# Relative-position bias tables and the value-cache layout moved from on-device construction to host preparation

A Trainium2 kernel in Tile, reviewed for correctness before it was run.

## The reference

~~~python
import math
import jax, jax.numpy as jnp
from jax import lax
import numpy as np
D_MODEL = 2048
BATCH = 1
SEQ = 256
DEPTH = 2
DEC_BATCH = 8
DEC_SEQ = 8
PAST_LEN = 1024
PAGE_SIZE = 128
H_A = 4
DK_A = 128
DV_A = 256
W_A = H_A * DV_A
RET_CHUNK = 128
ROPE_BASE = 10000.0
N_POOL_GROUPS = 4
W_B = 1024
GW_B = W_B // N_POOL_GROUPS
POOL_WINDOWS = (2, 4, 8, 16)
POOL_BUF = 15
H_C = 16
KV_C = 4
G_C = H_C // KV_C
HD_C = 64
W_C = H_C * HD_C
WINDOW = 128
ATT_BLOCK = 128
NUM_BUCKETS = 32
MAX_DISTANCE = 128
SPLITS = (H_A * DK_A, H_A * DK_A, W_A, W_A,
          W_B, W_B,
          H_C * HD_C, KV_C * HD_C, KV_C * HD_C, W_C,
          D_MODEL, D_MODEL, D_MODEL)
N_IN = 13824
LN_EPS = 1e-5
RMS_EPS = 1e-6
kernel_name = 'hybrid_retention_pool_swa_deepnorm_step'
def layer_norm(x, g, b):
    xf = x.astype(jnp.float32)
    mu = jnp.mean(xf, -1, keepdims=True)
    var = jnp.mean(jnp.square(xf - mu), -1, keepdims=True)
    return ((xf - mu) * lax.rsqrt(var + LN_EPS) * g.astype(jnp.float32) + b.astype(jnp.float32)).astype(x.dtype)
def rotary(x, pos):
    half = x.shape[-1] // 2
    inv = ROPE_BASE ** (-jnp.arange(half, dtype=jnp.float32) / half)
    ang = pos[:, None] * inv[None, :]
    cos = jnp.cos(ang)[None, :, None, :]
    sin = jnp.sin(ang)[None, :, None, :]
    x1, x2 = x[..., :half], x[..., half:]
    return jnp.concatenate([x1 * cos - x2 * sin, x1 * sin + x2 * cos], -1)
def retention(q, k, v, s0, pos0):
    B, T = q.shape[0], q.shape[1]
    C = min(RET_CHUNK, T)
    n = T // C
    pos = pos0 + jnp.arange(T, dtype=jnp.float32)
    q = rotary(q, pos)
    k = rotary(k, pos) * (DK_A ** -0.5)
    lg = jnp.log1p(-jnp.exp2(-5.0 - jnp.arange(H_A, dtype=jnp.float32)))
    idx = jnp.arange(C, dtype=jnp.float32)
    diff = idx[:, None] - idx[None, :]
    dmask = jnp.where(diff >= 0, jnp.exp(lg[:, None, None] * jnp.maximum(diff, 0.0)), 0.0)
    q_decay = jnp.exp(lg[None, :] * (idx[:, None] + 1.0))[None, :, :, None]
    k_decay = jnp.exp(lg[None, :] * (C - 1.0 - idx[:, None]))[None, :, :, None]
    chunk_decay = jnp.exp(lg * C)[None, :, None, None]
    def to_chunks(a):
        return a.reshape(B, n, C, *a.shape[2:]).swapaxes(0, 1)
    def step(s, inp):
        qc, kc, vc = inp
        sc = jnp.einsum('bihd,bjhd->bhij', qc, kc) * dmask
        o = jnp.einsum('bhij,bjhv->bihv', sc, vc) + jnp.einsum('bihd,bhdv->bihv', qc, s) * q_decay
        s = s * chunk_decay + jnp.einsum('bjhd,bjhv->bhdv', kc * k_decay, vc)
        return s, o
    s, o = lax.scan(step, s0, (to_chunks(q), to_chunks(k), to_chunks(v)))
    o = o.swapaxes(0, 1).reshape(B, T, H_A, DV_A)
    return o, s
def multi_scale_pool(u_ext, pos0, T):
    c = jnp.cumsum(u_ext, axis=1)
    c = jnp.concatenate([jnp.zeros_like(c[:, :1]), c], axis=1)
    pos = pos0 + jnp.arange(T)
    end = c[:, POOL_BUF + 1:]
    outs = []
    for g, w in enumerate(POOL_WINDOWS):
        lo, hi = g * GW_B, (g + 1) * GW_B
        start = c[:, POOL_BUF + 1 - w: POOL_BUF + 1 - w + T, lo:hi]
        cnt = jnp.minimum(pos + 1, w).astype(jnp.float32)
        outs.append((end[:, :, lo:hi] - start) / cnt[None, :, None])
    return jnp.concatenate(outs, -1) - u_ext[:, POOL_BUF:]
def t5_bucket(dist):
    max_exact = NUM_BUCKETS // 2
    d = dist.astype(jnp.float32)
    large = max_exact + (jnp.log(jnp.maximum(d, 1.0) / max_exact) / math.log(MAX_DISTANCE / max_exact)
                         * (NUM_BUCKETS - max_exact)).astype(jnp.int32)
    large = jnp.minimum(large, NUM_BUCKETS - 1)
    return jnp.where(dist < max_exact, dist, large)
def window_attention(q, k_ext, v_ext, pos0, sinks, rel_bias):
    B, T = q.shape[0], q.shape[1]
    bq = min(ATT_BLOCK, T)
    nb = T // bq
    span = bq + WINDOW
    kidx = (jnp.arange(nb) * bq)[:, None] + jnp.arange(span)[None, :]
    kb = k_ext[:, kidx]
    vb = v_ext[:, kidx]
    qb = q.reshape(B, nb, bq, KV_C, G_C, HD_C)
    s = jnp.einsum('bnqkgd,bnskd->bnkgqs', qb, kb).astype(jnp.float32) * (HD_C ** -0.5)
    dist = jnp.arange(bq)[:, None] + WINDOW - jnp.arange(span)[None, :]
    bias = rel_bias.astype(jnp.float32)[t5_bucket(jnp.maximum(dist, 0))]
    bias = bias.transpose(2, 0, 1).reshape(KV_C, G_C, bq, span)
    kpos = pos0 - WINDOW + kidx
    valid = ((dist >= 0) & (dist < WINDOW))[None] & (kpos >= 0)[:, None, :]
    s = jnp.where(valid[None, :, None, None], s + bias, jnp.finfo(jnp.float32).min)
    sink = sinks.astype(jnp.float32).reshape(KV_C, G_C)[None, None, :, :, None, None]
    m = jnp.maximum(jnp.max(s, -1, keepdims=True), sink)
    p = jnp.exp(s - m)
    p = p / (jnp.sum(p, -1, keepdims=True) + jnp.exp(sink - m))
    o = jnp.einsum('bnkgqs,bnskd->bnqkgd', p.astype(vb.dtype), vb)
    return o.reshape(B, T, W_C)
def mixer_layer(x, pos0, s_ret, win_k, win_v, pool_buf, w_in, w_ret_o, w_pool_map, pool_scale,
                w_pool_o, sinks, w_att_o, w_out, ln_g, ln_b, rel_bias, alpha):
    B, T, _ = x.shape
    dt = x.dtype
    f32 = jnp.float32
    h = x @ w_in
    offs = [int(o) for o in np.cumsum(SPLITS)[:-1]]
    qa, ka, va, ga, ub, gb, qc, kc, vc, gc, ma, mb, mc = jnp.split(h, offs, axis=-1)
    oa, s_new = retention(qa.reshape(B, T, H_A, DK_A).astype(f32), ka.reshape(B, T, H_A, DK_A).astype(f32),
                          va.reshape(B, T, H_A, DV_A).astype(f32), s_ret.astype(f32), pos0)
    oa = oa * lax.rsqrt(jnp.mean(oa * oa, -1, keepdims=True) + RMS_EPS)
    ya = (oa.reshape(B, T, W_A).astype(dt) * jax.nn.silu(ga)) @ w_ret_o
    u_ext = jnp.concatenate([pool_buf.astype(dt), ub], axis=1)
    p = multi_scale_pool(u_ext.astype(f32), pos0, T)
    p = jnp.einsum('btgc,gcd->btgd', p.reshape(B, T, N_POOL_GROUPS, GW_B), w_pool_map.astype(f32))
    p = p.reshape(B, T, W_B) * pool_scale.astype(f32)
    yb = (p.astype(dt) * jax.nn.silu(gb)) @ w_pool_o
    k_ext = jnp.concatenate([win_k.astype(dt), kc.reshape(B, T, KV_C, HD_C)], axis=1)
    v_ext = jnp.concatenate([win_v.astype(dt), vc.reshape(B, T, KV_C, HD_C)], axis=1)
    oc = window_attention(qc.reshape(B, T, H_C, HD_C), k_ext, v_ext, pos0, sinks, rel_bias)
    yc = (oc.astype(dt) * jax.nn.silu(gc)) @ w_att_o
    merged = jax.nn.sigmoid(ma) * ya + jax.nn.sigmoid(mb) * yb + jax.nn.sigmoid(mc) * yc
    y = merged @ w_out
    x_new = layer_norm(alpha * x + y, ln_g, ln_b)
    return x_new, s_new.astype(dt), k_ext[:, -WINDOW:], v_ext[:, -WINDOW:], u_ext[:, -POOL_BUF:]
def setup_inputs(seed: int = 0) -> dict:
    key = jax.random.key(seed)
    ks = jax.random.split(key, 20)
    beta = (8.0 * DEPTH) ** -0.25
    nrm = lambda k, shape: jax.random.normal(k, shape, dtype=jnp.float32)
    win = min(WINDOW, PAST_LEN)
    return {
        'x_prompt': nrm(ks[0], (BATCH, SEQ, D_MODEL)),
        'x_sample': nrm(ks[1], (DEC_BATCH, DEC_SEQ, D_MODEL)),
        'state_ret': nrm(ks[2], (DEPTH, DEC_BATCH, H_A, DK_A, DV_A)),
        'cache_win_k': nrm(ks[3], (DEPTH, DEC_BATCH, win, KV_C, HD_C)),
        'cache_win_v': nrm(ks[4], (DEPTH, DEC_BATCH, win, KV_C, HD_C)),
        'state_pool': nrm(ks[5], (DEPTH, DEC_BATCH, POOL_BUF, W_B)),
        'w_in': nrm(ks[6], (DEPTH, D_MODEL, N_IN)) * D_MODEL ** -0.5,
        'w_ret_o': nrm(ks[7], (DEPTH, W_A, D_MODEL)) * (W_A ** -0.5 * beta),
        'w_pool_map': nrm(ks[8], (DEPTH, N_POOL_GROUPS, GW_B, GW_B)) * GW_B ** -0.5,
        'pool_scale': 1.0 + 0.1 * nrm(ks[9], (DEPTH, W_B)),
        'w_pool_o': nrm(ks[10], (DEPTH, W_B, D_MODEL)) * (W_B ** -0.5 * beta),
        'attn_sinks': 0.5 * nrm(ks[11], (DEPTH, H_C)),
        'w_att_o': nrm(ks[12], (DEPTH, W_C, D_MODEL)) * (W_C ** -0.5 * beta),
        'w_out': nrm(ks[13], (DEPTH, D_MODEL, D_MODEL)) * (D_MODEL ** -0.5 * beta),
        'ln_g': 1.0 + 0.02 * nrm(ks[14], (DEPTH, D_MODEL)),
        'ln_b': 0.02 * nrm(ks[15], (DEPTH, D_MODEL)),
        'rel_bias': 0.5 * nrm(ks[16], (NUM_BUCKETS, H_C)),
    }
def reference(x_prompt, x_sample, state_ret, cache_win_k, cache_win_v, state_pool, w_in, w_ret_o,
              w_pool_map, pool_scale, w_pool_o, attn_sinks, w_att_o, w_out, ln_g, ln_b, rel_bias):
    alpha = (2.0 * DEPTH) ** 0.25
    dt = x_prompt.dtype
    bp = x_prompt.shape[0]
    zero_ret = jnp.zeros((bp, H_A, DK_A, DV_A), dt)
    zero_win = jnp.zeros((bp, WINDOW, KV_C, HD_C), dt)
    zero_pool = jnp.zeros((bp, POOL_BUF, W_B), dt)
    xp, xs = x_prompt, x_sample
    ret_p, ret_s, kp_l, ks_l, vp_l, vs_l, pp_l, ps_l = [], [], [], [], [], [], [], []
    for l in range(DEPTH):
        xp, r1, k1, v1, p1 = mixer_layer(xp, 0, zero_ret, zero_win, zero_win, zero_pool,
                                         w_in[l], w_ret_o[l], w_pool_map[l], pool_scale[l], w_pool_o[l],
                                         attn_sinks[l], w_att_o[l], w_out[l], ln_g[l], ln_b[l], rel_bias, alpha)
        xs, r2, k2, v2, p2 = mixer_layer(xs, PAST_LEN, state_ret[l], cache_win_k[l], cache_win_v[l], state_pool[l],
                                         w_in[l], w_ret_o[l], w_pool_map[l], pool_scale[l], w_pool_o[l],
                                         attn_sinks[l], w_att_o[l], w_out[l], ln_g[l], ln_b[l], rel_bias, alpha)
        ret_p.append(r1); ret_s.append(r2)
        kp_l.append(k1); ks_l.append(k2)
        vp_l.append(v1); vs_l.append(v2)
        pp_l.append(p1); ps_l.append(p2)
    return (xp, xs, jnp.stack(ret_p), jnp.stack(ret_s), jnp.stack(kp_l), jnp.stack(ks_l),
            jnp.stack(vp_l), jnp.stack(vs_l), jnp.stack(pp_l), jnp.stack(ps_l))
_drawn_inputs = setup_inputs
def setup_inputs(seed=0):
    import zlib
    import numpy as np
    out = dict(_drawn_inputs(seed))
    spreads = {}
    factors = {'pool_scale': 7.844, 'attn_sinks': 27.709, 'w_att_o': 3.17, 'rel_bias': 8.0}
    for name, (base, spread) in spreads.items():
        noise = np.random.default_rng([zlib.crc32(name.encode()), seed]).standard_normal(out[name].shape)
        drawn = base * np.exp(spread * noise) if base else spread * noise
        out[name] = __import__('jax').numpy.asarray(drawn.astype(out[name].dtype))
    for name, factor in factors.items():
        out[name] = (out[name] * factor).astype(out[name].dtype)
    return out
~~~

## The kernel before

This version passed the check below.

Parts that the change does not touch are left out, as marked.

~~~python
import math
from collections import deque
from contextlib import ExitStack
import numpy as np
import concourse.bass as bass
import concourse.tile as tile
from concourse import mybir
from concourse.masks import make_identity
F32 = mybir.dt.float32
F32R = mybir.dt.float32r
AF = mybir.ActivationFunctionType
ALU = mybir.AluOpType
AX = mybir.AxisListType
D = 2048
DEPTH = 2
NP = 256
NB, NT = 8, 8
T = NP + NB * NT
PAST = 1024
HA, DK, DV = 4, 128, 256
POOL_BUF = 15
POOL_W = (2, 4, 8, 16)
EXT = POOL_BUF + NP
HW = POOL_BUF + NT
EXTW = EXT + NB * HW
BUCKET_START = list(range(17)) + [19, 21, 24, 27, 31, 35, 40, 46, 52, 59, 67, 77, 87, 99, 113]
NEG = -3.0e38
ROW = 128 * 384
ALPHA = (2.0 * DEPTH) ** 0.25
LN_EPS, RMS_EPS = 1e-5, 1e-6
SPLITS = (512, 512, 1024, 1024, 1024, 1024, 1024, 256, 256, 1024, 2048, 2048, 2048)
NAMES = ("qa", "ka", "va", "ga", "ub", "gb", "qc", "kc", "vc", "gc", "ma", "mb", "mc")
OFF = dict(zip(NAMES, np.concatenate([[0], np.cumsum(SPLITS)[:-1]]).tolist()))
CHUNK_US, SLACK_US, LATE_US = 3.26, 3.0, 1.0
CH = 8
def att_rows(t):
    p, g = divmod(t, 4)
    lo, hi = (2 * p) * 4 + g, (2 * p + 1) * 4 + g
    return np.concatenate([np.arange(lo * 64, lo * 64 + 64), np.arange(hi * 64, hi * 64 + 64)])
def n_k(kind):
    return {"ya": 8, "yb": 8, "yc": 8, "pm": 2}.get(kind, 16)
def layer_groups():
    g = [[("kc", 0), ("vc", 0), ("qc", 0), ("qc", 1)]]
    g += [[("qc", t)] for t in (2, 3)]
    g += [[("kc", 1)], [("vc", 1)]] + [[("qc", t)] for t in (4, 5, 6, 7)]
    late = [("ub", i) for i in range(8)]
    for h in range(HA):
        late += [("qa", h), ("ka", h), ("va", 2 * h), ("va", 2 * h + 1)]
    for i, job in enumerate(late):
        g.append([job])
        if i in (4, 6, 8, 10):
# ... lines 52 to 64 left out
NBLK = len(layer_blocks())
NCHUNK = DEPTH * NBLK // CH
assert NBLK % CH == 0
def free(ap):
    return math.prod(ap.shape[1:])
class Job:
    __slots__ = ("kind", "i", "ps", "left", "w")
    def __init__(self, kind, i):
        self.kind, self.i, self.ps, self.left = kind, i, None, n_k(kind)
class Step:
    def __init__(self, ctx, tc, io):
        self.tc, self.nc, self.io = tc, tc.nc, io
        pool = lambda n, b, **kw: ctx.enter_context(tc.tile_pool(name=n, bufs=b, **kw))
        self.cp = pool("const", 1)
        self.gp = pool("gran", 24)
        self.mp = pool("mid", 13)
        self.np = pool("mini", 6)
        self.sp = pool("small", 8)
        self.wp = pool("w", 4)
        self.hp = pool("wh", 3)
        self.lp = pool("wl", 3)
        self.pd = pool("psd", 3, space=bass.MemoryType.PSUM)
        self.pp = pool("psp", 5, space=bass.MemoryType.PSUM)
        self.dp = pool("dram", 1, space=bass.MemoryType.DRAM)
        self.raw, self.H, self.L = {}, {}, {}
        self.busy = {"a": 0.0, "v": 0.0, "p": 0.0}
        self.lanes = {"att": deque(), "ret0": deque(), "ret1": deque()}
        self.misc = []
    def g(self, shape, dt=F32, name="g"):
        return self.gp.tile(shape, dt, tag="g", name=name)
    def m(self, shape, dt=F32, name="m"):
        return self.mp.tile(shape, dt, tag="m", name=name)
    def n(self, shape, dt=F32, name="n"):
        return self.np.tile(shape, dt, tag="n", name=name)
    def s(self, n, name="s"):
        return self.sp.tile([128, n], F32, tag="s", name=name)
    def p(self, shape, dt=F32, name="p"):
        return self.pp.tile(shape, dt, tag="p", name=name)
    def const(self, name, shape, src=None, eng=None):
        t = self.cp.tile(shape, F32, tag=name, name=name)
        if src is not None:
            (eng or self.nc.gpsimd).dma_start(out=t, in_=src)
        return t
    def load(self, c, parts=((0, CH),)):
        if c < NCHUNK:
            if c not in self.raw:
                t = self.wp.tile([128, CH, 128], F32, tag="w", name="w")
                self.raw[c] = t
            for i, j in parts:
                self.nc.sync.dma_start(out=self.raw[c][:, i:j], in_=self.io["w"][c, :, i:j])
    def split_h(self, c, parts=((0, CH),)):
        if c < NCHUNK:
            if c not in self.H:
                h = self.hp.tile([128, CH, 128], F32R, tag="h", name="h")
# ... lines 119 to 121 left out
    def split_l(self, c, parts=((0, CH),)):
        if c < NCHUNK:
            if c not in self.L:
                lo = self.lp.tile([128, CH, 128], F32R, tag="l", name="l")
                self.L[c] = lo
            eng = None
            if c > 8 and self.busy["v"] > 0.5 and self.busy["p"] < 0:
                eng = self.nc.gpsimd
            for i, j in parts:
                self.tt(self.L[c][:, i:j], self.raw[c][:, i:j], self.H[c][:, i:j].bitcast(F32), ALU.subtract, eng)
# ... lines 132 to 138 left out
    def tt(self, out, a, b, op, eng=None):
        if eng is None:
            self.busy["v"] += 0.15 + free(out) / 960.0
        else:
            self.busy["p"] += 0.15 + free(out) / 380.0
        (eng or self.nc.vector).tensor_tensor(out=out, in0=a, in1=b, op=op)
    def stt(self, out, a, s, b, op0, op1):
        self.busy["v"] += 0.15 + free(out) / 960.0
        self.nc.vector.scalar_tensor_tensor(out=out, in0=a, scalar=s, in1=b, op0=op0, op1=op1)
    def ts(self, out, a, s1, s2=None, op0=ALU.mult, op1=ALU.add):
        self.busy["v"] += 0.15 + free(out) / 1500.0
        if s2 is None:
            self.nc.vector.tensor_scalar(out=out, in0=a, scalar1=s1, scalar2=None, op0=op0)
        else:
            self.nc.vector.tensor_scalar(out=out, in0=a, scalar1=s1, scalar2=s2, op0=op0, op1=op1)
    def mm(self, out, lhsT, rhs, start=True, stop=True):
        self.nc.tensor.matmul(out, lhsT=lhsT, rhs=rhs, start=start, stop=stop)
    def add_mm(self, out, lhsT, rhs):
        self.nc.tensor.matmul(out, lhsT=lhsT, rhs=rhs, start=False, stop=True, skip_group_check=True)
    def tr(self, out, in_):
        n = in_.shape[0]
        ident = self.ident_r if in_.dtype == F32R else self.ident
        self.nc.tensor.transpose(out, in_, ident[:n, :n])
    def hl(self, h, lo, src):
        self.copy(h, src)
        self.tt(lo, src, h.bitcast(F32), ALU.subtract)
    def rsqrt(self, y, v, t):
        self.busy["v"] += 0.8
        self.nc.vector.reciprocal(out=y, in_=t)
        self.stt(t, y, -0.5, y, ALU.mult, ALU.mult)
        self.tt(t, t, v, ALU.mult)
        self.stt(y, t, 1.5, y, ALU.add, ALU.mult)
    def sums(self, out, src, first):
        for g in range(4):
            o = out[32 * g:32 * g + 32, :]
            a = src[:, 80 * g:80 * g + 80]
            if first:
                self.mm(o, self.ones[:, 0:32], a)
            else:
                self.add_mm(o, self.ones[:, 0:32], a)
    def fold(self, y):
        h = self.n([128, 80], F32R, name="sp_h")
        t = self.n([128, 80], name="sp_t")
        r = self.m([128, 4, 80], F32R, name="sp_r")
        self.nc.vector.tensor_copy(out=h, in_=y)
        self.stt(t, h[:].bitcast(F32), self.flip[:, 0:1], y, ALU.mult, ALU.add)
        self.tt(r, t.unsqueeze(1).to_broadcast([128, 4, 80]), self.bmask, ALU.mult)
        return r
    def spread(self, r):
        ps = self.p([128, T])
        self.mm(ps, self.ones_r, r.rearrange("p g i -> p (g i)"))
        return ps
    def token_sums(self, src):
        ps = self.p([128, 3])
        for i, t in enumerate((0, 128, 192)):
            self.mm(ps[:, i:i + 1], src[:, t:t + 128], self.ones[:, 0:1])
        return ps
    def token_rows(self, y):
        ps = self.p([128, T])
        for i, (t, r) in enumerate(((0, 0), (128, 0), (256, 64))):
            ident = self.ident[:, r:128]
            self.mm(ps[:, t:t + 128 - r], y[:, i:i + 1].to_broadcast([128, 128]), ident)
        return ps
    def bg(self, lane, gen):
# ... lines 203 to 228 left out
            return
        while self.step(lane):
            pass
    def setup(self):
        nc, io = self.nc, self.io
        self.ident = self.const("ident", [128, 128])
        make_identity(nc, self.ident[:])
        self.ident_r = self.cp.tile([128, 128], F32R, tag="ident_r", name="ident_r")
        nc.vector.tensor_copy(out=self.ident_r, in_=self.ident)
        self.ones = self.const("ones", [128, 128])
        nc.vector.memset(self.ones, 1.0)
        self.ones_r = self.cp.tile([128, 128], F32R, tag="ones_r", name="ones_r")
        nc.vector.memset(self.ones_r[:].bitcast(F32), 1.0)
        yield
        self.rot = self.const("rot", [128, 2, T], io["c_rot"], nc.sync)
        self.sinkP = self.const("sinkP", [128, DEPTH, 16], io["sink_p"], nc.sync)
        self.sinkS = self.const("sinkS", [128, DEPTH, 4], io["sink_s"], nc.sync)
        self.nsinkP = self.const("nsinkP", [128, DEPTH, 16])
        self.nsinkS = self.const("nsinkS", [128, DEPTH, 4])
        yield
        yield
        self.ts(self.nsinkP, self.sinkP, -1.0)
        self.ts(self.nsinkS, self.sinkS, -1.0)
        zt = self.m([16, 384], name="zt")
        rb = self.m([16, 32], name="rb")
        nc.sync.dma_start(out=rb, in_=io["rel"])
        nc.vector.memset(zt, NEG)
        yield
        yield
        self.copy(zt[:, 240:256], rb[:, 16:32])
        for n in range(16, 32):
            a = BUCKET_START[n]
            b = (BUCKET_START + [128])[n + 1] - 1
            nc.vector.tensor_copy(
                out=zt[:, 255 - b:256 - a],
                in_=rb[:, 31 - n:32 - n].to_broadcast([16, b - a + 1]),
            )
        zd = self.dp.tile([16, 128, 384], F32, name="zd")
        nc.gpsimd.dma_start(out=zd, in_=zt.unsqueeze(1).to_broadcast([16, 128, 384]))
        self.zd = zd[:]
        yield
        self.dmask = self.const("dmask", [128, HA, 128], io["c_dmask"])
        self.qdec = self.const("qdec", [128, HA, 128], io["c_qdec"])
        self.maskS = self.const("maskS", [128, HA, 128], io["c_masks"])
        self.kdec = self.const("kdec", [128, HA], io["c_kdec"])
        self.kdecS = self.const("kdecS", [128, HA, NT], io["c_kdecs"])
        self.cnt = self.const("cnt", [128, 4, 16], io["c_cnt"])
        self.pscale = self.const("pscale", [128, DEPTH, 8], io["pool_scale"])
        self.lng = self.const("lng", [128, DEPTH, 16], io["ln_g"])
        self.lnb = self.const("lnb", [128, DEPTH, 16], io["ln_b"])
        self.bmask = self.const("bmask", [128, 4, 80], io["c_bmask"])
        self.flip = self.const("flip", [128, 2], io["c_flip"])
        yield
        self.biasS = self.const("biasS", [128, 4, 160])
        nc.vector.memset(self.biasS, NEG)
        for _ in range(8):
            yield
        for kv in range(4):
            row = self.zd.offset + 4 * kv * ROW
            for b4 in range(4):
                r = slice(32 * b4, 32 * b4 + 32)
                for o, n, c0 in ((127, 128, 0), (255, 8, 128 + 8 * b4)):
                    src = bass.AP(self.zd.tensor, row + o, [[ROW, 4], [383, 8], [1, n]])
                    nc.sync.dma_start(out=self.biasS[r, kv, c0:c0 + n], in_=src)
                if b4 % 2:
                    yield
    def run(self):
        nc = self.nc
        self.x_in = [self.g([128, 4, T], name=f"xin{i}") for i in range(4)]
        def load_x(k, n):
            nc.sync.dma_start(
                out=self.x_in[k // 4][:, k % 4:k % 4 + n, :], in_=self.io["x"][:, k:k + n, :]
            )
        self.load(0, ((0, 4),))
        load_x(0, 1)
        load_x(1, 1)
        self.load(0, ((4, 8),))
        load_x(2, 2)
        self.load(1)
        load_x(4, 4)
        self.load(2)
        load_x(8, 4)
        self.load(3)
        load_x(12, 4)
        self.bg("misc", self.setup())
        self.begin_layer(0)
        for k in range(2):
            self.split_h(0, ((4 * k, 4 * k + 4),))
            self.split_l(0, ((4 * k, 4 * k + 4),))
# ... lines 318 to 350 left out
    def block(self, job, k, c, pos):
        if job.ps is None:
            if job.kind == "qc" and job.i == 1:
                job.ps = self.p([128, T])
            else:
                job.ps = self.pd.tile([128, T], F32, tag="d", name="d")
# ... lines 357 to 393 left out
        self.oA = None
    def need_x(self, k):
        while self.xk <= k:
            try:
                next(self.x_gen)
            except StopIteration:
                pass
            self.xk += 1
    def x_from_input(self):
        self.x = ([], [])
        for k in range(16):
            if k % 4 == 0:
                self.x[0].append(self.g([128, 4, T], F32R, name=f"xh{k}"))
                self.x[1].append(self.g([128, 4, T], F32R, name=f"xl{k}"))
            h, lo = self.part(self.x, k)
            self.hl(h, lo, self.x_in[k // 4][:, k % 4, :])
            yield
    def before(self, kind, i):
        if kind[0] == "g" and i == 0:
            for lane in {"gb": (), "ga": ("ret0", "ret1"), "gc": ("att",)}[kind]:
                self.drain(lane)
            self.gated[kind[1]] = self.pair(2, kind)
        if kind == "mb" and i == 0:
            for o, src in (("o_wkc", "ckr"), ("o_wvc", "cv")):
                self.nc.gpsimd.dma_start(out=self.io[o][self.l], in_=self.io[src][self.l, :, NT:, :])
        if kind == "yb" and i == 0:
            self.acc = [self.g([128, 4, T], name=f"acc{n}") for n in range(4)]
        if kind == "yc" and i == 0:
            self.merged = self.pair(4, "mg")
        if kind == "wo" and i == 0:
            self.z = [self.g([128, 4, T], name=f"z{n}") for n in range(4)]
    def rotary(self, ps, dst, scale):
        sw = self.m([128, T], name="sw")
        t = self.m([128, T], name="rt")
        self.copy(sw[0:64, :], ps[64:128, :])
        self.copy(sw[64:128, :], ps[0:64, :])
        if scale is None:
            self.tt(t, ps, self.rot[:, 0, :], ALU.mult)
            self.tt(sw, sw, self.rot[:, 1, :], ALU.mult)
        else:
            self.stt(t, ps, scale, self.rot[:, 0, :], ALU.mult, ALU.mult)
            self.stt(sw, sw, scale, self.rot[:, 1, :], ALU.mult, ALU.mult)
        self.tt(dst, t, sw, ALU.add)
    def done_qa(self, h, ps):
        nc = self.nc
        a1 = self.g([128, 1280], name="a1")
        a2 = self.g([128, 5, 256], name="a2")
        nc.gpsimd.memset(a2[:, 0:3, :], 0.0)
        q = a1[:, 0:T]
        self.rotary(ps, q, None)
        self.tt(a1[:, 640:768], q[:, 128:256], self.qdec[:, h, :], ALU.mult)
        qs = q[:, 256:T].rearrange("p (b t) -> p b t", b=NB)
        pads = a2.rearrange("p n (b c) -> p n b c", b=NB)
        nc.vector.tensor_copy(out=pads[:, 0, :, 0:NT], in_=qs)
        self.tt(pads[:, 1, :, 0:NT], qs, self.qdec[:, h, 0:NT].unsqueeze(1).to_broadcast([128, NB, NT]), ALU.mult)
        self.ret[h] = dict(a1=a1, a2=a2)
    def done_ka(self, h, ps):
        nc, r = self.nc, self.ret[h]
        c1 = self.g([128, 4, 256], F32R, name="c1")
        vp = self.m([128, 2, 256], F32R, name="vp")
        nc.gpsimd.memset(c1[:, 0, :].bitcast(F32), 0.0)
        nc.gpsimd.memset(vp[:].bitcast(F32), 0.0)
        k = r["a1"][:, T:2 * T]
        self.rotary(ps, k, DK ** -0.5)
        ks = k[:, 256:T].rearrange("p (b t) -> p b t", b=NB)
        kp = r["a2"][:, 2, :].rearrange("p (b r t) -> p b r t", b=NB, t=NT)
        nc.vector.tensor_copy(out=kp[:, :, 0:3, :], in_=ks.unsqueeze(2).to_broadcast([128, NB, 3, NT]))
        kd = self.n([128, NB, NT], name="kd")
        self.tt(kd, ks, self.kdecS[:, h, :].unsqueeze(1).to_broadcast([128, NB, NT]), ALU.mult)
        kdp = c1[:, 0, :].rearrange("p (b r t) -> p b r t", b=NB, t=NT)
        self.copy(kdp[:, :, 0, :], kd)
        self.copy(kdp[:, :, 2, :], kd)
        self.tt(kdp[:, :, 1, :], kd, kdp[:, :, 0, :].bitcast(F32), ALU.subtract)
        r["c1"], r["vp"], r["v"] = c1, vp, []
    def done_va(self, i, ps):
        h, vt = divmod(i, 2)
        r = self.ret[h]
        if not vt:
            r["s0"] = [self.g([128, 2, 2, DV], name=f"s0{n}") for n in range(2)]
            for n in range(2):
                self.nc.sync.dma_start(out=r["s0"][n], in_=self.io["s0"][self.l, h, :, 2 * n:2 * n + 2])
        v = self.m([128, T], name="vf")
        self.copy(v, ps)
        r["v"].append(v)
        vs = v[:, 256:T].rearrange("p (b t) -> p b t", b=NB)
        vp = r["vp"][:, vt, :].rearrange("p (b r t) -> p b r t", b=NB, t=NT)
        self.copy(vp[:, :, 0, :], vs)
        self.copy(vp[:, :, 1, :], vs)
# ... lines 482 to 484 left out
    def retention(self, l, h, r):
        nc = self.nc
        lg = np.log1p(-np.exp2(np.float32(-5.0 - h)))
        a1, a2, c1, vp, s0, vf = r["a1"], r["a2"], r["c1"], r["vp"], r["s0"], r["v"]
        q, k = a1[:, 0:T], a1[:, T:2 * T]
# ... lines 490 to 511 left out
        for c in range(2):
            self.mm(pm[:, c, :], a2[:, 2, 128 * c:128 * c + 128], a2[:, 0, 128 * c:128 * c + 128])
        self.tt(sm, ps, self.dmask[:, h, :].unsqueeze(1).to_broadcast([128, 2, 128]), ALU.mult)
        self.tt(smS, pm, self.maskS[:, h, :].unsqueeze(1).to_broadcast([128, 2, 128]), ALU.mult)
        smh = self.n([128, 2, 128], F32R, name="smh")
        smr = self.n([128, 2, 128], F32R, name="smr")
        nc.vector.tensor_copy(out=smh, in_=smS)
        self.stt(smr, smh[:].bitcast(F32), self.flip[:, 1:2], smS, ALU.mult, ALU.add)
        yield
# ... lines 521 to 548 left out
        for vt in range(2):
            vc = slice(128 * vt, 128 * vt + 128)
            self.mm(po[:, vt, 0:128], vtok[:, 0, vc], sm[:, 0, :])
            self.mm(po[:, vt, 128:256], vtok[:, 1, vc], sm[:, 1, :], True, False)
# ... lines 553 to 556 left out
        self.stt(s2, s1, float(np.exp(lg * 128)), pS, ALU.mult, ALU.add)
        nc.gpsimd.dma_start(out=self.io["o_retp"][l, h], in_=s2)
        yield
        for b in range(4):
            rr = slice(32 * b, 32 * b + 32)
            pu = self.p([128, 2, 256])
            for c in range(2):
# ... lines 564 to 566 left out
            if b % 2:
                nc.gpsimd.dma_start(out=self.io["o_rets"][l, h, :, b - 1:b + 1], in_=s0[b // 2])
                yield
        pt = self.p([128, 2, 2, 128])
# ... lines 571 to 598 left out
        yield
    def gate(self, b, j, ps, src):
        g = self.m([128, T], name="gt")
        self.act(out=g, in_=ps, func=AF.Silu)
        self.tt(g, g, src, ALU.mult)
        h, lo = self.part(self.gated[b], j)
        self.hl(h, lo, g)
    def done_ga(self, j, ps):
        self.gate("a", j, ps, self.oA[j // 4][:, j % 4, :])
    def done_ub(self, j, ps):
        nc, l = self.nc, self.l
        if j == 0:
            self.hist = self.g([128, 8, NB, POOL_BUF], name="hist")
            nc.sync.dma_start(out=self.hist, in_=self.io["pool"][l])
            self.pout = self.g([128, 8, 9, POOL_BUF], name="pout")
            self.preB = [self.g([128, 4, T], name=f"preB{n}") for n in range(2)]
        e = self.m([128, EXTW], name="ext")
        nc.vector.memset(e[:, 0:POOL_BUF], 0.0)
        es = e[:, EXT:].rearrange("p (b u) -> p b u", u=HW)
        nc.vector.tensor_copy(out=es[:, :, 0:POOL_BUF], in_=self.hist[:, j])
        self.copy(e[:, POOL_BUF:EXT], ps[:, 0:NP])
        self.copy(es[:, :, POOL_BUF:], ps[:, NP:T].rearrange("p (b t) -> p b t", t=NT))
# ... lines 621 to 624 left out
    def pooling(self, l, j, e, es, pout, pt):
# ... lines 626 to 641 left out
            p[:, NP:T].rearrange("p (b t) -> p b t", t=NT), cs[:, :, POOL_BUF:], 1.0 / w,
            es[:, :, POOL_BUF:], ALU.mult, ALU.subtract,
        )
        yield
        self.copy(pt[:, 0, j % 2, :], p)
        self.copy(pout[:, j, 0, :], e[:, EXT - POOL_BUF:EXT])
        self.copy(pout[:, j, 1:9, :], es[:, :, NT:HW])
        if j == 7:
            self.nc.gpsimd.dma_start(out=self.io["o_pool"][l], in_=pout)
        yield
        self.tt(pt[:, 1, j % 2, :], p, pt[:, 0, j % 2, :].bitcast(F32), ALU.subtract)
    def done_pm(self, j, ps):
        self.ts(self.preB[j // 4][:, j % 4, :], ps, self.pscale[:, self.l, j:j + 1])
    def done_gb(self, j, ps):
        self.gate("b", j, ps, self.preB[j // 4][:, j % 4, :])
    def done_kc(self, p, ps):
        nc, l = self.nc, self.l
        kv = self.g([128, 2, T], name="kv")
        self.copy(kv[:, 0, :], ps)
        nc.gpsimd.dma_start(out=self.io["o_wk"][l, p], in_=kv[:, 0, 128:T])
        ck = self.g([128, NB, 128], name="ck")
        nc.sync.dma_start(out=ck, in_=self.io["ck"][l, p])
        cv = self.g([128, NB, 128], name="cv")
        nc.sync.dma_start(
            out=cv, in_=self.io["cv"][l, :, :, 128 * p:128 * p + 128].rearrange("b s d -> s b d")
        )
        self.att[p] = dict(kv=kv, ck=ck, cv=cv)
    def done_vc(self, p, ps):
        nc, l = self.nc, self.l
        kv = self.att[p]["kv"]
        self.copy(kv[:, 1, :], ps)
        nc.gpsimd.dma_start(out=self.io["o_wv"][l, p], in_=kv[:, 1, 128:T])
        self.att[p]["q"] = self.g([128, 4, T], name="qC")
    def done_qc(self, t, ps):
        p, g = divmod(t, 4)
        self.copy(self.att[p]["q"][:, g, :], ps)
        if g == 3:
            self.bg("att", self.attention(self.l, p, self.att[p]))
    def softmax(self, s, n, sink, nsink):
        nc = self.nc
        mx, nm, es, sm, rec = (self.s(n) for _ in range(5))
        self.busy["v"] += 0.3 + free(s) / 960.0
        nc.vector.tensor_reduce(out=mx, in_=s, op=ALU.max, axis=AX.X)
        self.stt(nm, mx, -1.0, nsink, ALU.mult, ALU.min)
        self.tt(es, sink, nm, ALU.add)
        def exps():
            self.act(out=es, in_=es, func=AF.Exp)
            for i in range(n):
                self.act(
                    out=s[:, i, :], in_=s[:, i, :], func=AF.Exp, bias=nm[:, i:i + 1], accum_out=sm[:, i:i + 1]
                )
        def scale():
            self.tt(sm, sm, es, ALU.add)
            nc.vector.reciprocal(out=rec, in_=sm)
            for i in range(n):
                self.ts(s[:, i, :], s[:, i, :], rec[:, i:i + 1])
        return exps, scale
    def attention(self, l, p, a):
        nc = self.nc
        kv, ck, cv, q = a["kv"], a["ck"], a["cv"], a["q"]
        kT, vT = kv[:, 0, :], kv[:, 1, :]
        qs = self.m([128, 2, 4, 4, NT], name="qS")
        for g in range(4):
            nc.gpsimd.tensor_copy(
                out=qs[:, :, :, g, :].rearrange("p c b t -> p (c b) t"),
                in_=q[:, g, NP:T].rearrange("p (b t) -> p b t", t=NT),
            )
        qsf = qs.rearrange("p c b g t -> p c (b g t)")
        vt = self.m([128, 512], name="vtok")
        vtok = vt[:, 0:256].rearrange("p (c v) -> p c v", c=2)
        vn = vt[0:32, 256:512].rearrange("p (c v) -> p c v", c=2)
        bias = []
        def load_bias(hf):
            b = self.g([128, 4, 256], name="bias")
            row = 4 * (2 * p + hf) * ROW
            src = bass.AP(self.zd.tensor, self.zd.offset + row + 127, [[383, 128], [ROW, 4], [1, 256]])
            nc.sync.dma_start(out=b, in_=src)
            bias.append(b)
        def sinks(hf, g, n):
            h = slice(4 * (2 * p + hf) + g, 4 * (2 * p + hf) + g + n)
            return self.sinkP[:, l, h], self.nsinkP[:, l, h]
        halves = [slice(64 * hf, 64 * hf + 64) for hf in range(2)]
        load_bias(0)
        load_bias(1)
        yield
        pv = self.p([128, 4, 128])
        for c in range(2):
            self.tr(pv[:, c, :], vT[:, 128 * c:128 * c + 128])
            self.tr(pv[0:32, 2 + c, :], vT[:, NP + 32 * c:NP + 32 * c + 32])
        self.copy(vtok, pv[:, 0:2, :])
        self.copy(vn, pv[0:32, 2:4, :])
        self.oC[p] = oC = self.g([128, 4, T], name="oC")
        yield
        qx = self.g([128, 2, 4, 128], F32R, name="qx")
        kx = self.g([128, 3, 256], F32R, name="kx")
        pt0 = self.g([128, 2, 4, 128], name="pt0")
        for hf, r in enumerate(halves):
            self.copy(kx[r, hf, :], kT[r, 0:256])
            self.copy(qx[r, hf], q[r, :, 128:256])
        yield
# ... lines 742 to 808 left out
        def sample(c):
            sT = {}
            def make():
# ... lines 812 to 814 left out
                for b in range(4):
                    o = slice(32 * b, 32 * b + 32)
                    for hf, r in enumerate(halves):
                        self.mm(ps[hf][o, 0:128], qsf[r, c, o], ck[r, 4 * c + b, :])
                return ps
            def biased(ps):
                s = self.m([128, 2, 160], name="sc")
                for hf in range(2):
                    bs = self.biasS[:, 2 * p + hf, :]
                    self.stt(s[:, hf, 0:128], ps[hf][:, 0:128], 0.125, bs[:, 0:128], ALU.mult, ALU.add)
                    self.stt(s[:, hf, 128:160], ps[hf][:, 224:256], 0.125, bs[:, 128:160], ALU.mult, ALU.add)
                ks = slice(2 * p, 2 * p + 2)
                return s, 2, self.sinkS[:, l, ks], self.nsinkS[:, l, ks]
            def turned(s):
# ... lines 829 to 835 left out
            def values():
                t = sT[0]
                po = self.p([128, 4, 4, NT])
                for hf, r in enumerate(halves):
                    self.mm(po[r], vn[:, c, r], t[0:32, 2 + hf, :])
                    for b in range(4):
                        self.add_mm(po[r, b], cv[:, 4 * c + b, r], t[:, hf, 32 * b:32 * b + 32])
                cols = oC[:, :, NP + 32 * c:NP + 32 * c + 32].rearrange("p g (b t) -> p b g t", t=NT)
                self.copy(cols, po)
# ... lines 845 to 863 left out
    def done_ya(self, j, ps):
        t = self.m([128, T], name="ya")
        self.tt(t, self.sig.pop(j), ps, ALU.mult)
        a = self.acc[j // 4][:, j % 4, :]
        self.tt(a, a, t, ALU.add, self.nc.gpsimd)
    def done_yc(self, j, ps):
        t = self.m([128, T], name="yc")
# ... lines 871 to 874 left out
    def done_wo(self, j, ps):
# ... lines 876 to 885 left out
        if j == 1:
# ... lines 887 to 891 left out
            self.Q = self.m([128, T], name="Q")
            self.nc.vector.tensor_copy(out=self.S, in_=self.z[0][:, 0, :])
            self.act(out=self.Q, in_=self.z[0][:, 0, :], func=AF.Square)
        sq = self.m([128, T], name="sqz")
# ... lines 896 to 915 left out
    def norm(self, l, zs, final):
# ... lines 917 to 920 left out
        M = self.m([128, T], name="M")
# ... lines 922 to 940 left out
        for k in range(1, 4):
            center(k, nc.gpsimd)
        self.x = ([], [])
        for k in range(4):
# ... lines 945 to 961 left out
        def rest():
# ... lines 963 to 967 left out
            for k in range(16):
                if k < 12:
                    center(k + 4, nc.gpsimd)
                if k < 13:
                    scaled(k + 3)
# ... lines 973 to 978 left out
    def last(self, tile_of, center, affine, affine_v, pR):
        nc = self.nc
        R = self.m([128, T], name="R")
        own = (1, 4, 6, 9, 12, 14)
        rest = [k for k in range(16) if k not in own]
        def scaled(k, by, eng=None):
            self.tt(tile_of(k), tile_of(k), by, ALU.mult, eng)
        for k in rest[:3]:
            center(k)
        for k in own[:2]:
            center(k, nc.gpsimd)
        scaled(rest[0], pR)
        self.copy(R, pR)
        for n, k in enumerate(own):
            scaled(k, R, nc.gpsimd)
            if n + 2 < len(own):
                center(own[n + 2], nc.gpsimd)
        done = set()
        for i, k in enumerate(rest):
            if i:
                scaled(k, pR)
            if i + 3 < len(rest):
                center(rest[i + 3])
            ready = [k] + [o for o in own if o < k and o not in done]
            if k == rest[-1]:
                ready = [k] + [o for o in own if o not in done]
            for o in ready:
                if o in (5, 8, 11, 15):
# ... lines 1007 to 1010 left out
                if o ^ 1 in done:
                    e = o & 14
                    nc.sync.dma_start(out=self.io["o_x"][:, e:e + 2, :], in_=self.z[e // 4][:, e % 4:e % 4 + 2, :])
        assert len(done) == 16
    def finish(self):
        self.norm(DEPTH - 1, self.z, True)
def constants():
    f = np.float32
    half = DK // 2
    inv = (10000.0 ** (-np.arange(half) / half)).astype(f)
    pos = np.concatenate([np.arange(NP), np.tile(PAST + np.arange(NT), NB)]).astype(f)
    ang = (pos[None, :] * inv[:, None]).astype(f)
    cos, sin = np.cos(ang).astype(f), np.sin(ang).astype(f)
    rot = np.stack([np.concatenate([cos, cos]), np.concatenate([-sin, sin])], axis=1)
    lg = np.log1p(-np.exp2(-5.0 - np.arange(HA, dtype=f))).astype(f)
    i = np.arange(128, dtype=f)
    diff = i[None, :] - i[:, None]
    dmask = np.where(diff[:, None, :] >= 0, np.exp(lg[None, :, None] * np.maximum(diff, 0)[:, None, :]), 0)
    qdec = np.broadcast_to(np.exp(lg[:, None] * (i + 1)[None, :]), (128, HA, 128))
    kdec = np.exp(lg[None, :] * (127.0 - i)[:, None])
    kdecs = np.broadcast_to(np.exp(lg[:, None] * (7.0 - np.arange(NT, dtype=f))[None, :]), (128, HA, NT))
    r = np.arange(128)
    jb, jg, jt = r // 32, (r % 32) // 8, r % 8
    ok = (jb[:, None] == jb[None, :]) & (jg[:, None] < 3) & (jg[None, :] == 0)
    dt = (jt[None, :] - jt[:, None]).astype(f)
    masks = np.where((ok & (dt >= 0))[:, None, :], np.exp(lg[None, :, None] * np.maximum(dt, 0)[:, None, :]), 0)
    cnt = np.broadcast_to((1.0 / (1.0 + np.arange(16)))[None, None, :], (128, 4, 16))
    bmask = np.zeros((128, 4, 80))
    for g in range(4):
        bmask[32 * g:32 * g + 2, g] = 1
    flip = -np.stack([r % 32 == 1, jg == 1], axis=1).astype(f)
    c = dict(c_bmask=bmask, c_flip=flip, c_rot=rot, c_dmask=dmask, c_qdec=qdec, c_kdec=kdec, c_kdecs=kdecs, c_masks=masks, c_cnt=cnt)
    return {k: np.ascontiguousarray(v, dtype=f) for k, v in c.items()}
def weight_blocks(a):
    w = np.empty((NCHUNK, 128, CH, 128), np.float32)
    n = 0
    for l in range(DEPTH):
        for kind, i, k in layer_blocks():
            if kind == "pm":
                g, j = divmod(i, 2)
                blk = a["w_pool_map"][l, g, 128 * k:128 * k + 128, 128 * j:128 * j + 128]
            elif kind in ("ya", "yb"):
                src = a["w_ret_o" if kind == "ya" else "w_pool_o"]
                blk = src[l, 128 * k:128 * k + 128, 128 * i:128 * i + 128]
            elif kind == "yc":
                blk = a["w_att_o"][l][att_rows(k), 128 * i:128 * i + 128]
            elif kind == "wo":
                blk = a["w_out"][l, 128 * k:128 * k + 128, 128 * i:128 * i + 128]
            elif kind in ("qc", "gc"):
                blk = a["w_in"][l, 128 * k:128 * k + 128][:, OFF[kind] + att_rows(i)]
            else:
                o = OFF[kind] + 128 * i
                blk = a["w_in"][l, 128 * k:128 * k + 128, o:o + 128]
            w[n // CH, :, n % CH, :] = blk
            n += 1
    return w
OUTPUTS = {
    "o_x": (128, 16, T),
    "o_retp": (DEPTH, HA, DK, DV),
    "o_rets": (DEPTH, HA, DK, 4, 2, DV),
    "o_wk": (DEPTH, 2, 128, 192),
    "o_wv": (DEPTH, 2, 128, 192),
    "o_wkc": (DEPTH, NB, 120, 256),
    "o_wvc": (DEPTH, NB, 120, 256),
    "o_pool": (DEPTH, 128, 8, 9, POOL_BUF),
}
def kernel(**inputs):
    import concourse.bacc as bacc
    from concourse.bass_utils import run_bass_kernel_spmd
    a = {k: np.asarray(v) for k, v in inputs.items()}
    x = np.concatenate([a["x_prompt"].reshape(NP, D), a["x_sample"].reshape(NB * NT, D)])
    sink_s = a["attn_sinks"].reshape(DEPTH, 4, 4)
    sink_s = np.broadcast_to(sink_s.transpose(2, 0, 1)[None, :, None], (4, 4, NT, DEPTH, 4)).reshape(128, DEPTH, 4)
    perkt = lambda v, n: v.reshape(DEPTH, n, 128).transpose(2, 0, 1)
    arrays = dict(
        w=weight_blocks(a),
        x=x.T.reshape(16, 128, T).transpose(1, 0, 2),
        s0=a["state_ret"].reshape(DEPTH, 2, 4, HA, DK, DV).transpose(0, 3, 4, 2, 1, 5),
        ck=a["cache_win_k"].reshape(DEPTH, NB, 128, 2, 128).transpose(0, 3, 4, 1, 2),
        ckr=a["cache_win_k"].reshape(DEPTH, NB, 128, 256),
        cv=a["cache_win_v"].reshape(DEPTH, NB, 128, 256),
        pool=a["state_pool"].reshape(DEPTH, NB, POOL_BUF, 8, 128).transpose(0, 4, 3, 1, 2),
        pool_scale=perkt(a["pool_scale"], 8),
        ln_g=perkt(a["ln_g"], 16),
        ln_b=perkt(a["ln_b"], 16),
        rel=a["rel_bias"].T[:, ::-1],
        sink_p=np.broadcast_to(a["attn_sinks"][None], (128, DEPTH, 16)),
        sink_s=sink_s,
        **constants(),
    )
    arrays = {k: np.ascontiguousarray(v) for k, v in arrays.items()}
    nc = bacc.Bacc("TRN2", target_bir_lowering=False, num_devices=1)
    io = {}
    for k, v in arrays.items():
        io[k] = nc.dram_tensor(k, v.shape, mybir.dt.from_np(v.dtype), kind="ExternalInput").ap()
    for k, shape in OUTPUTS.items():
        io[k] = nc.dram_tensor(k, shape, F32, kind="ExternalOutput").ap()
    with tile.TileContext(nc) as tc:
        with ExitStack() as ctx:
            st = Step(ctx, tc, io)
            with tc.manual_schedule():
                st.run()
                st.finish()
    r = run_bass_kernel_spmd(nc, [arrays], core_ids=[0]).results[0]
    xo = r["o_x"].transpose(2, 1, 0).reshape(T, D)
    outs = [xo[:NP].reshape(1, NP, D), xo[NP:].reshape(NB, NT, D)]
    outs.append(r["o_retp"].reshape(DEPTH, 1, HA, DK, DV))
    outs.append(r["o_rets"].transpose(0, 4, 3, 1, 2, 5).reshape(DEPTH, NB, HA, DK, DV))
    for n, o in (("o_wk", "o_wkc"), ("o_wv", "o_wvc")):
        new = r[n].transpose(0, 3, 1, 2)
        outs.append(new[:, :128].reshape(DEPTH, 1, 128, 4, 64))
        new = new[:, 128:].reshape(DEPTH, NB, NT, 256)
        outs.append(np.concatenate([r[o], new], axis=2).reshape(DEPTH, NB, 128, 4, 64))
    pool = r["o_pool"].transpose(0, 3, 4, 2, 1).reshape(DEPTH, 9, POOL_BUF, 1024)
    outs += [pool[:, 0:1], pool[:, 1:]]
    return tuple(np.ascontiguousarray(o) for o in outs)
~~~

## The change

The kernel used to build the bucketed bias in SBUF, replicate it into a DRAM scratch tile, and read it back through skewed access patterns. The new version has `bias_tables` compute the prompt table `bias_p` and the sample table `bias_s` on the host, already masked with `NEG` and laid out as the tiles need them. Each is then fetched with a plain contiguous DMA. The value cache also gets a host layout `[l, p, s, b, d]`, so its load is contiguous, and a second copy `cvr` in the old layout feeds the cache output.

~~~diff
--- before.py
+++ after.py
@@ -24,9 +24,8 @@
 HW = POOL_BUF + NT
 EXTW = EXT + NB * HW
 BUCKET_START = list(range(17)) + [19, 21, 24, 27, 31, 35, 40, 46, 52, 59, 67, 77, 87, 99, 113]
 NEG = -3.0e38
-ROW = 128 * 384
 ALPHA = (2.0 * DEPTH) ** 0.25
 LN_EPS, RMS_EPS = 1e-5, 1e-6
 SPLITS = (512, 512, 1024, 1024, 1024, 1024, 1024, 256, 256, 1024, 2048, 2048, 2048)
 NAMES = ("qa", "ka", "va", "ga", "ub", "gb", "qc", "kc", "vc", "gc", "ma", "mb", "mc")
@@ -84,9 +83,8 @@
         self.hp = pool("wh", 3)
         self.lp = pool("wl", 3)
         self.pd = pool("psd", 3, space=bass.MemoryType.PSUM)
         self.pp = pool("psp", 5, space=bass.MemoryType.PSUM)
-        self.dp = pool("dram", 1, space=bass.MemoryType.DRAM)
         self.raw, self.H, self.L = {}, {}, {}
         self.busy = {"a": 0.0, "v": 0.0, "p": 0.0}
         self.lanes = {"att": deque(), "ret0": deque(), "ret1": deque()}
         self.misc = []
@@ -248,26 +246,8 @@
         yield
         yield
         self.ts(self.nsinkP, self.sinkP, -1.0)
         self.ts(self.nsinkS, self.sinkS, -1.0)
-        zt = self.m([16, 384], name="zt")
-        rb = self.m([16, 32], name="rb")
-        nc.sync.dma_start(out=rb, in_=io["rel"])
-        nc.vector.memset(zt, NEG)
-        yield
-        yield
-        self.copy(zt[:, 240:256], rb[:, 16:32])
-        for n in range(16, 32):
-            a = BUCKET_START[n]
-            b = (BUCKET_START + [128])[n + 1] - 1
-            nc.vector.tensor_copy(
-                out=zt[:, 255 - b:256 - a],
-                in_=rb[:, 31 - n:32 - n].to_broadcast([16, b - a + 1]),
-            )
-        zd = self.dp.tile([16, 128, 384], F32, name="zd")
-        nc.gpsimd.dma_start(out=zd, in_=zt.unsqueeze(1).to_broadcast([16, 128, 384]))
-        self.zd = zd[:]
-        yield
         self.dmask = self.const("dmask", [128, HA, 128], io["c_dmask"])
         self.qdec = self.const("qdec", [128, HA, 128], io["c_qdec"])
         self.maskS = self.const("maskS", [128, HA, 128], io["c_masks"])
         self.kdec = self.const("kdec", [128, HA], io["c_kdec"])
@@ -278,21 +258,9 @@
         self.lnb = self.const("lnb", [128, DEPTH, 16], io["ln_b"])
         self.bmask = self.const("bmask", [128, 4, 80], io["c_bmask"])
         self.flip = self.const("flip", [128, 2], io["c_flip"])
         yield
-        self.biasS = self.const("biasS", [128, 4, 160])
-        nc.vector.memset(self.biasS, NEG)
-        for _ in range(8):
-            yield
-        for kv in range(4):
-            row = self.zd.offset + 4 * kv * ROW
-            for b4 in range(4):
-                r = slice(32 * b4, 32 * b4 + 32)
-                for o, n, c0 in ((127, 128, 0), (255, 8, 128 + 8 * b4)):
-                    src = bass.AP(self.zd.tensor, row + o, [[ROW, 4], [383, 8], [1, n]])
-                    nc.sync.dma_start(out=self.biasS[r, kv, c0:c0 + n], in_=src)
-                if b4 % 2:
-                    yield
+        self.biasS = self.const("biasS", [128, 4, 160], io["bias_s"])
     def run(self):
         nc = self.nc
         self.x_in = [self.g([128, 4, T], name=f"xin{i}") for i in range(4)]
         def load_x(k, n):
@@ -413,9 +381,9 @@
             for lane in {"gb": (), "ga": ("ret0", "ret1"), "gc": ("att",)}[kind]:
                 self.drain(lane)
             self.gated[kind[1]] = self.pair(2, kind)
         if kind == "mb" and i == 0:
-            for o, src in (("o_wkc", "ckr"), ("o_wvc", "cv")):
+            for o, src in (("o_wkc", "ckr"), ("o_wvc", "cvr")):
                 self.nc.gpsimd.dma_start(out=self.io[o][self.l], in_=self.io[src][self.l, :, NT:, :])
         if kind == "yb" and i == 0:
             self.acc = [self.g([128, 4, T], name=f"acc{n}") for n in range(4)]
         if kind == "yc" and i == 0:
@@ -661,11 +629,9 @@
         nc.gpsimd.dma_start(out=self.io["o_wk"][l, p], in_=kv[:, 0, 128:T])
         ck = self.g([128, NB, 128], name="ck")
         nc.sync.dma_start(out=ck, in_=self.io["ck"][l, p])
         cv = self.g([128, NB, 128], name="cv")
-        nc.sync.dma_start(
-            out=cv, in_=self.io["cv"][l, :, :, 128 * p:128 * p + 128].rearrange("b s d -> s b d")
-        )
+        nc.sync.dma_start(out=cv, in_=self.io["cv"][l, p])
         self.att[p] = dict(kv=kv, ck=ck, cv=cv)
     def done_vc(self, p, ps):
         nc, l = self.nc, self.l
         kv = self.att[p]["kv"]
@@ -712,11 +678,9 @@
         vn = vt[0:32, 256:512].rearrange("p (c v) -> p c v", c=2)
         bias = []
         def load_bias(hf):
             b = self.g([128, 4, 256], name="bias")
-            row = 4 * (2 * p + hf) * ROW
-            src = bass.AP(self.zd.tensor, self.zd.offset + row + 127, [[383, 128], [ROW, 4], [1, 256]])
-            nc.sync.dma_start(out=b, in_=src)
+            nc.sync.dma_start(out=b, in_=self.io["bias_p"][2 * p + hf])
             bias.append(b)
         def sinks(hf, g, n):
             h = slice(4 * (2 * p + hf) + g, 4 * (2 * p + hf) + g + n)
             return self.sinkP[:, l, h], self.nsinkP[:, l, h]
@@ -1040,8 +1004,22 @@
         bmask[32 * g:32 * g + 2, g] = 1
     flip = -np.stack([r % 32 == 1, jg == 1], axis=1).astype(f)
     c = dict(c_bmask=bmask, c_flip=flip, c_rot=rot, c_dmask=dmask, c_qdec=qdec, c_kdec=kdec, c_kdecs=kdecs, c_masks=masks, c_cnt=cnt)
     return {k: np.ascontiguousarray(v, dtype=f) for k, v in c.items()}
+def bias_tables(rel):
+    bucket = np.searchsorted(np.array(BUCKET_START), np.arange(128), side="right") - 1
+    row = np.concatenate([rel[bucket], np.full((1, 16), NEG, np.float32)])
+    def table(dist):
+        return row[np.where((dist >= 0) & (dist < 128), dist, 128)]
+    q, k = np.arange(128), np.arange(256)
+    bp = table(128 + q[:, None] - k[None, :]).reshape(128, 256, 4, 4)
+    b4, g, t = np.arange(128) // 32, np.arange(128) % 32 // 8, np.arange(128) % 8
+    c = np.arange(160)
+    new = t[:, None] - (c[None, :] - 128) % 8
+    own = (c[None, :] - 128) // 8 == b4[:, None]
+    dist = np.where(c[None, :] < 128, 128 + t[:, None] - c[None, :], np.where(own, new, -1))
+    bs = table(dist).reshape(128, 160, 4, 4)[np.arange(128), :, :, g]
+    return dict(bias_p=bp.transpose(2, 0, 3, 1), bias_s=bs.transpose(0, 2, 1))
 def weight_blocks(a):
     w = np.empty((NCHUNK, 128, CH, 128), np.float32)
     n = 0
     for l in range(DEPTH):
@@ -1087,14 +1065,15 @@
         x=x.T.reshape(16, 128, T).transpose(1, 0, 2),
         s0=a["state_ret"].reshape(DEPTH, 2, 4, HA, DK, DV).transpose(0, 3, 4, 2, 1, 5),
         ck=a["cache_win_k"].reshape(DEPTH, NB, 128, 2, 128).transpose(0, 3, 4, 1, 2),
         ckr=a["cache_win_k"].reshape(DEPTH, NB, 128, 256),
-        cv=a["cache_win_v"].reshape(DEPTH, NB, 128, 256),
+        cv=a["cache_win_v"].reshape(DEPTH, NB, 128, 2, 128).transpose(0, 3, 2, 1, 4),
+        cvr=a["cache_win_v"].reshape(DEPTH, NB, 128, 256),
         pool=a["state_pool"].reshape(DEPTH, NB, POOL_BUF, 8, 128).transpose(0, 4, 3, 1, 2),
         pool_scale=perkt(a["pool_scale"], 8),
         ln_g=perkt(a["ln_g"], 16),
         ln_b=perkt(a["ln_b"], 16),
-        rel=a["rel_bias"].T[:, ::-1],
+        **bias_tables(a["rel_bias"]),
         sink_p=np.broadcast_to(a["attn_sinks"][None], (128, DEPTH, 16)),
         sink_s=sink_s,
         **constants(),
     )
~~~

## The check

The check is the build for the chip, then a run in the instruction-level simulator with its race detector on. The run must end, and the outputs must be finite and agree with the reference within bounds. The ways it can end:

A. it passes
B. a data race: two accesses to the same memory (SBUF, PSUM or DRAM) that nothing orders, a PSUM bank conflict among them
C. a semaphore race: a wait that different increments can meet, or an increment or clear that is not ordered with a wait and can change what the wait sees
D. deadlock or hang: instructions wait on each other for ever, whether the build finds the cycle, the simulator stops, or the run times out
E. NaN or inf turns up in an output or on the way
F. wrong values: finite, but they differ from the reference by more than the check allows
G. a read of memory that was never written or still holds another tile's data, or an access out of bounds
H. the build refuses the kernel: no space, an operand or instruction that the hardware rules do not allow, or a check of the builder such as low-precision accumulation
I. the chip stops the program with an error

## The review, before the run

**Prompt bias.** The old source was `[[383, 128], [ROW, 4], [1, 256]]` from `row + 127`. For query q and key k it reads column 127 + k - q of row q. Column c of `zt` held distance 255 - c, so the distance is 128 + q - k. The new line is `table(128 + q[:, None] - k[None, :])`, the same distance. Its result (128, 256, 16) is reshaped to (q, k, kv, g), and `transpose(2, 0, 3, 1)` gives (kv, q, g, k). `bias_p[2 * p + hf]` is therefore [128, 4, 256], the shape of tile `b`, and head 4·kv + g matches the old `4 * (2 * p + hf)` base.

**Bucket and mask.** `BUCKET_START` has 17 + 15 = 32 entries. `searchsorted(..., side="right") - 1` gives 0 at distance 0, 16 at distances 16 to 18, 17 at 19 and 31 from 113 to 127. The old loop filled the same ranges. Distances outside 0..127 select row 128, which is `NEG`; the old table left columns below 128 and above 255 at `NEG`. The value -3.0e38 fits float32, as before.

**Sample bias.** The old partition order was 32·b4 + 8·g + t, from `[[ROW, 4], [383, 8], [1, n]]`. The new `b4`, `g` and `t` decode r in that order. Offset 127 gave 128 + t - c for the 128 cached keys. Offset 255 gave t - j at columns 128 + 8·b4 + j. The new `np.where` gives both, and -1 for another batch's new keys, hence `NEG`.

The index `[np.arange(128), :, :, g]` deserves care. Its two advanced indices are separated by slices, so the paired axis comes first and the result is (128, 160, 4). `transpose(0, 2, 1)` makes it (128, 4, 160), equal to `biasS`. Every byte is written by one DMA, so losing the `NEG` memset leaves nothing unwritten.

**Value cache.** The reshape to (l, b, s, p, d) and `transpose(0, 3, 2, 1, 4)` give (l, p, s, b, d). `io["cv"][l, p]` is [128, 8, 128], what `"b s d -> s b d"` produced. `before` now reads `cvr`, which keeps the old shape, so `[self.l, :, NT:, :]` is still [8, 120, 256] for `o_wvc`.

**Ordering.** Tile orders the `biasS` DMA before its readers in `biased`, and each `bias` DMA before its use. The inputs are read-only DRAM. The scratch `zd`, which was written once and read through hand-built patterns, is gone, so one DRAM dependency disappears. No semaphore is written by hand.

**Slots.** `zt` and `rb` leave tag "m" (13 slots), so pressure there only falls. Its largest tile is still `vp` at 2 KiB. `biasS` keeps its own constant slot and size. `bias`, `ck` and `cv` take "g" slots at the same places in the code. PSUM is untouched.

**Trace order.** This is the place that deserves the least trust. `setup` drops from 23 yields to 4, and the removed `self.copy` no longer adds to the busy estimates. Under `manual_schedule` this can shift engine choice and lane interleaving. The constants are now created earlier, so no attribute is missing when attention starts. Attention for p = 0 is queued only after `("qc", 3)`, by which time about 96 blocks of 16-deep work have been traced. The old first attention step already needed `self.zd`. Lane state from there on should be nearly unchanged. A new cycle over "g" or "p" slots is possible only through a small drift in the lane stepper, whose code is not shown.

**Other checks.** In the shown code no use of `ROW`, `self.dp`, `self.zd` or `io["rel"]` survives. Two `**` expansions with keywords between them are legal, and the key names do not collide. All arrays are float32 and made contiguous. The DMAs use 128 partitions with 4 KiB rows for `bias` and `cv`, and 2560 bytes for `biasS`. No engine instruction has a new operand form. Bias values match the old ones bit for bit.

Chances: A 93%, B 1%, C 0.5%, D 2%, E 0.5%, F 1.5%, G 0.5%, H 0.8%, I 0.2%.

Forecast: A

## The result

The version passed the check. It also gave the right result on a Trainium2 chip.

## Which parts matter

Each of these was run through the same check:

- the change without its part at lines 665 to 667 (from `nc.sync.dma_start(`) of the kernel before: was refused by the build ("IndexError: slice (Some(0), Some(128), None) for dimension 3 is out of range [0, 8] for [2, 2, 128, 8, 128] /   line 1093, in kernel: st.run() /   line 310, in run: self.block_low(jobs, k)")

## Why

The version holds because the host tables carry the same numbers as the device construction and land in the same tile shapes. The first points follow from the code; a run with one part left out decides the coupling of the value-cache load.

**Prompt bias.** The old read started at `row + 127` with `[[383, 128], [ROW, 4], [1, 256]]`. Query q and key k met column 127 + k - q, and column c held distance 255 - c, which gives 128 + q - k. The new line is `table(128 + q[:, None] - k[None, :])`. The reshape to `(128, 256, 4, 4)` and `transpose(2, 0, 3, 1)` give (kv, q, g, k), so `bias_p[2 * p + hf]` fills tile `b` of shape [128, 4, 256]. Both head axes have length 4. A transpose that swapped kv and g would keep every shape and give wrong finite values (not run).

**Buckets.** `side="right"` followed by `- 1` sends distance 16 to bucket 16 and distance 0 to bucket 0. With `side="left"`, distance 16 would go to bucket 15 and distance 0 to index -1, the last bucket, with no shape error (not run).

**Sample bias.** Partition 32·b4 + 8·g + t reads distance 128 + t - c for the cached keys. In its own eight new columns it reads t - j, and everywhere else -1, which selects the `NEG` row. This matches the reference, where `dist` is the query index plus `WINDOW` minus the key index. The index `[np.arange(128), :, :, g]` puts the paired axis first, giving (128, 160, 4). Then `bs.transpose(0, 2, 1)` is the [128, 4, 160] of `biasS`. One DMA writes the whole tile, so the removed `NEG` memset leaves no unwritten byte.

**Value cache.** Host and device changes depend on each other here. `transpose(0, 3, 2, 1, 4)` makes `cv` a [2, 2, 128, 8, 128] array, and `io["cv"][l, p]` takes [128, 8, 128] from it. With the change lacking its part at lines 665 to 667, the old slice `128 * p:128 * p + 128` fell on the batch axis. The build refused it: "slice (Some(0), Some(128), None) for dimension 3 is out of range [0, 8] for [2, 2, 128, 8, 128]".

**The second reader.** `before` needs the old layout for `o_wvc` and now reads `cvr`. Had it stayed on `cv`, the source would be [2, 120, 8, 128] against [8, 120, 256]. Both hold 245,760 elements, but whether the build would refuse the pair or copy wrong data was not run.

**Ordering.** `biasS` and `bias` are pool tiles, each filled by one DMA, so Tile orders the load before the readers. Their sources are input tensors that the code shown never writes. The old path wrote `zd` by DMA and read it back through hand-built patterns; that write-to-read dependency is gone.

**Not settled.** No run separates the bias tables from the value cache. `setup` falls from 23 yields to 4 and drops one `self.copy`, which can move the interleaving. The pass shows that this program is free of deadlock and detected races; the stepper and the load-balancing code are only partly shown, so the size of the shift is not known.

## On a chip

The chip run gave the right result, so for this version the simulator pass leaves no question of correctness that the evidence raises. It says nothing of speed: whether loading `bias_p`, `bias_s` and the reordered `cv` directly is faster than the removed DRAM round trip of the bias and the old strided load of `cv` rests on nothing shown.

## The review in hindsight

The forecast was right. The deciding step was working each table back to a distance: "column 127 + k - q of row q" against `128 + q - k`, and the same for both sample offsets. Tracing the separated advanced indices to (128, 160, 4) closed the most likely source of silently wrong values. Following both readers of the value cache closed the layout change, and the refused run confirms that the load had to change with the array.

There is one small gap. The review did not mention that the `biasS` load moves from `nc.sync` to the `nc.gpsimd` default of `const`. Ordering does not depend on this, since Tile tracks the tile whichever engine issues the DMA, but a change of issuing queue belongs in the list of things checked.

The 2% left on a deadlock fitted the partly shown stepper. The counts given there, 23 yields to 4 and 96 blocks before the first attention is queued, agree with the code.

## What to carry to other kernels

When a host array changes layout, list every device reader of that array and work out each slice against the new dimensions. The run with the old value-cache slice was refused because 128 exceeded the axis length of 8; axes of equal length give no such warning, so derive those index by index. Replacing a DRAM write and read-back with a direct load of an input also removes a dependency: the Trainium skill's "DMA: Bandwidth & Descriptors" says that a DMA reading what an earlier DMA wrote must wait for that DMA's completion semaphore, and that a shared queue does not order the two.
